# A change to a kernel

A Trainium2 kernel in raw Bass. Each change is traced through the code before it is run; then its result is given, and at the end why.

## The inputs

From the reference program:

~~~python
D_MODEL = 1024
BATCH = 1
SEQ = 256
DEPTH = 2
ROPE_THETA = 500000.0
NORM_EPS = 1e-6
QBLOCK = 128
N_BRANCH = 3
MLA_HEADS = 8
MLA_NOPE = 64
MLA_ROPE = 32
MLA_V = 64
MLA_Q_RANK = 384
MLA_KV_RANK = 256
HEAD_DIM = 64
PARTIAL_ROT_DIM = HEAD_DIM // 4
DIL_CONFIGS = ((128, 1), (512, 4), (2048, 16))
DIL_GROUPS = len(DIL_CONFIGS)
DIL_HEADS = 6
DIFF_HEADS = 4
D_FF = 2816
CONV_WIDTH = 3
GATE_COLS = N_BRANCH * D_MODEL
MLA_COLS = MLA_Q_RANK + MLA_KV_RANK + MLA_ROPE
DIL_COLS = DIL_GROUPS * 3 * DIL_HEADS * HEAD_DIM
DIFF_COLS = 3 * DIFF_HEADS * 2 * HEAD_DIM
IN_COLS = GATE_COLS + MLA_COLS + DIL_COLS + DIFF_COLS
SPLITS = [GATE_COLS, GATE_COLS + MLA_COLS, GATE_COLS + MLA_COLS + DIL_COLS]
MLA_OUT = MLA_HEADS * MLA_V
DIL_OUT = DIL_HEADS * HEAD_DIM
DIFF_OUT = DIFF_HEADS * 2 * HEAD_DIM
kernel_name = 'hybrid_mla_dilated_diff_encoder'
_drawn_inputs = setup_inputs
def setup_inputs(seed: int = 0) -> dict:
    key = jax.random.key(seed)
    ks = jax.random.split(key, 24)
    f32 = jnp.float32
    def nrm(k, shape, scale):
        return jax.random.normal(k, shape, f32) * scale
    def gain(k, n):
        return 1.0 + 0.02 * jax.random.normal(k, (DEPTH, n), f32)
    x = jax.random.normal(ks[0], (BATCH, SEQ, D_MODEL), f32)
    positions = jnp.arange(SEQ, dtype=jnp.int32)[None, :] + jax.random.randint(ks[1], (BATCH, 1), 0, 1024, dtype=jnp.int32)
    return {
        'x': x,
        'positions': positions,
        'attn_pre_norm': gain(ks[2], D_MODEL),
        'w_in': nrm(ks[3], (DEPTH, D_MODEL, IN_COLS), D_MODEL ** -0.5),
        'mla_q_norm': gain(ks[4], MLA_Q_RANK),
        'mla_w_uq': nrm(ks[5], (DEPTH, MLA_Q_RANK, MLA_HEADS * (MLA_NOPE + MLA_ROPE)), MLA_Q_RANK ** -0.5),
        'mla_kv_norm': gain(ks[6], MLA_KV_RANK),
        'mla_w_ukv': nrm(ks[7], (DEPTH, MLA_KV_RANK, MLA_HEADS * (MLA_NOPE + MLA_V)), MLA_KV_RANK ** -0.5),
        'diff_lambda': nrm(ks[8], (DEPTH, 4, HEAD_DIM), 0.1),
        'diff_subln': gain(ks[9], 2 * HEAD_DIM),
        'w_branch_mla': nrm(ks[10], (DEPTH, MLA_OUT, D_MODEL), MLA_OUT ** -0.5),
        'w_branch_dil': nrm(ks[11], (DEPTH, DIL_OUT, D_MODEL), DIL_OUT ** -0.5),
        'w_branch_diff': nrm(ks[12], (DEPTH, DIFF_OUT, D_MODEL), DIFF_OUT ** -0.5),
        'w_out': nrm(ks[13], (DEPTH, D_MODEL, D_MODEL), D_MODEL ** -0.5),
        'attn_post_norm': gain(ks[14], D_MODEL),
        'ffn_pre_norm': gain(ks[15], D_MODEL),
        'w_up': nrm(ks[16], (DEPTH, D_MODEL, 2 * D_FF), D_MODEL ** -0.5),
        'ffn_conv': nrm(ks[17], (DEPTH, CONV_WIDTH, 2 * D_FF), CONV_WIDTH ** -0.5),
        'w_down': nrm(ks[18], (DEPTH, D_FF, D_MODEL), D_FF ** -0.5),
        'ffn_post_norm': gain(ks[19], D_MODEL),
    }
def setup_inputs(seed=0):
    import zlib
    import numpy as np
    out = dict(_drawn_inputs(seed))
    spreads = {}
    factors = {'mla_q_norm': 8.0,
     'mla_kv_norm': 8.0,
     'ffn_post_norm': 3.623,
     'diff_lambda': 3.863,
     'diff_subln': 8.0}
    for name, (base, spread) in spreads.items():
        noise = np.random.default_rng([zlib.crc32(name.encode()), seed]).standard_normal(out[name].shape)
        drawn = base * np.exp(spread * noise) if base else spread * noise
        out[name] = __import__('jax').numpy.asarray(drawn.astype(out[name].dtype))
    for name, factor in factors.items():
        out[name] = (out[name] * factor).astype(out[name].dtype)
    return out
~~~

## The kernel

This version passes the check below. Parts that the changes do not touch are left out, as marked.

~~~python
from contextlib import ExitStack
import math
import numpy as np
import concourse.bass as bass
from concourse import mybir
F32 = mybir.dt.float32
F32R = mybir.dt.float32r
BF16 = mybir.dt.bfloat16
I32 = mybir.dt.int32
ALU = mybir.AluOpType
ACT = mybir.ActivationFunctionType
AX = mybir.AxisListType
P = 128
D = 1024
SEQ = 256
DEPTH = 2
NT = SEQ // P
KD = D // P
EPS = 1e-6
MLA_H, NOPE, ROPE, MLA_V = 8, 64, 32, 64
QK_M = NOPE + ROPE
# ... lines 22 to 25 left out
D_FF = 2816
FT = D_FF // P
MLA0 = 3 * D
DIL0 = MLA0 + MLA_COLS
DIFF0 = DIL0 + DIL_G * 3 * DIL_H * HD
MLA_SCALE = float(QK_M) ** -0.5
SCALE = float(HD) ** -0.5
MASKED = -(2.0 ** 100)
# ... lines 34 to 40 stand in the diff
NU = D_FF // 256
def plan_pieces():
    pieces = []
    for c in range(2):
        pieces += [("mla", c, k, 4, 336) for k in (0, 4)]
    pieces += [("diff", 0, k, 4, 512) for k in (0, 4)]
    pieces += [("diff", 1, 0, 4, 512), ("uq", 0, 0, 3, 384), ("diff", 1, 4, 4, 512), ("uq", 1, 0, 3, 384)]
    pieces += [("diff", 2, 0, 4, 512), ("ukv", 0, 0, 2, 512), ("diff", 2, 4, 4, 512), ("ukv", 1, 0, 2, 512)]
# ... lines 49 to 63 left out
PIECES = plan_pieces()
NPIECE = len(PIECES)
OUT0 = PIECES.index(("out", 0, 0, 4, 512))
UP0 = PIECES.index(("up", 0, 0, 8, 256))
# ... lines 68 to 70 left out
def staged_by(n):
    kind, c, k0, nk, _ = PIECES[n]
    if kind in ("uq", "ukv") or (k0 + nk == 8 and ((kind == "diff" and c < 2) or (kind == "dil" and c % 3 < 2))):
# ... lines 74 to 78 left out
def plan_steps():
# ... lines 80 to 129 left out
    s.append(("tp", 26))
    w()
    s.append(("tp", 27))
    w()
    s.append(("pv", 10))
    while n < PIECES.index(("out", 0, 0, 4, 512)):
        w()
# ... lines 137 to 143 stand in the diff
    return s
STEPS = plan_steps()
T_ORDER = [x for x in STEPS if x[0] in ("tq", "tp", "td")]
T_OF = {x: n for n, x in enumerate(T_ORDER)}
# ... lines 148 to 150 left out
def plan_tiles():
    tiles, first = [], {}
    for n, (kind, c, k0, nk, cols) in enumerate(PIECES):
# ... lines 154 to 157 left out
        first[n] = len(tiles)
# ... lines 159 to 162 left out
TILES, FIRST_TILE = plan_tiles()
NTILE = len(TILES)
assert NTILE % NB == 0
BY_DVE = ("bmla", "bdiff", "bdil", "out", "down")
# ... lines 167 to 175 left out
    kind, c = TILES[m][0:2]
    return max(n for n, x in enumerate(PIECES) if x[0] == kind and (kind == "down" or x[1] == c))
DONE_ORDER = sorted(range(NTILE), key=lambda m: (completing_piece(m), m))
def full_count(m):
    return sum(1 for x in DONE_ORDER[:DONE_ORDER.index(m) + 1] if x not in GROUP_END)
def emptied(n):
    who = "dve" if TILES[n][0] in BY_DVE else "act"
    if TILES[n][0] in ("out", "down"):
# ... lines 184 to 189 stand in the diff
          if kind in ("uq", "ukv") or (kind == "diff" and c < 2) or (kind == "dil" and c % 3 < 2)]
STAGE_OF = {n: s for s, n in enumerate(STAGED)}
# ... lines 192 to 200 stand in the diff
    out, rest = [], 2 * math.pi
    for _ in range(3):
        e = math.floor(math.log2(rest))
        q = 2.0 ** (e - 7)
        c = math.floor(rest / q) * q
        out.append(c)
# ... lines 207 to 210 left out
def build_trunk(nc, a, out):
    with ExitStack() as ctx:
        def sb(name, shape, dt=F32, scope=ctx):
            return scope.enter_context(nc.sbuf_tensor(name, shape, dt))
        def sem(name):
            return ctx.enter_context(nc.semaphore(name))
        sb("pad_512", [P, 96])
        x = sb("x_rows", [P, NT, D])
        hT_hi = sb("hT_hi", [P, KD, SEQ], F32R)
        hT_lo = sb("hT_lo", [P, KD, SEQ], F32R)
# ... lines 221 to 223 left out
        post_gain = sb("post_gain", [P, D])
        ident = sb("ident", [P, P])
# ... lines 226 to 228 left out
        par_all = sb("par_all", [P, DEPTH, NPAR])
# ... lines 230 to 232 left out
        minus_half = sb("minus_half", [P, 1])
# ... lines 234 to 236 left out
        mean_squares = sb("mean_squares", [P, 6])
        roots = sb("roots", [P, 6])
        sb("pad_512_b", [P, 32])
        with ExitStack() as one:
# ... lines 241 to 244 left out
            mla_seq = sb("mla_seq", [P, NT, 704], scope=one)
# ... lines 246 to 255 left out
        with ExitStack() as two:
# ... lines 257 to 260 left out
            merged = sb("merged", [P, NT, D], scope=two)
            sb("pad_merged", [P, 256], scope=two)
            sb("pad_two", [P, NT * DIL_G * 384 + SRING * 512], scope=two)
            xn = sb("x_normed", [P, NT, D], scope=two)
# ... lines 265 to 286 left out
        bank = [ctx.enter_context(nc.psum_tensor(f"bank{i}", [P, 512], F32)) for i in range(8)]
# ... lines 288 to 295 left out
        ss = small[:, 0:8]
# ... lines 297 to 305 left out
        raw_landed = [sem(f"raw_landed{i}") for i in range(RING)]
        hi_done, lo_done, piece_used = sem("hi_done"), sem("lo_done"), sem("piece_used")
        tile_full, tile_emptied_act, tile_emptied_dve = sem("tile_full"), sem("tile_emptied_act"), sem("tile_emptied_dve")
        roped = sem("roped")
        turn_full, turn_hi, turn_emptied = sem("turn_full"), sem("turn_hi"), sem("turn_emptied")
        t_full, t_emptied = sem("t_full"), sem("t_emptied")
        score_full, max_done, exp_done, probs_ready = sem("score_full"), sem("max_done"), sem("exp_done"), sem("probs_ready")
        o_full, o_hi, o_emptied = sem("o_full"), sem("o_hi"), sem("o_emptied")
        diff_rows, diff_hi, diff_lo = sem("diff_rows"), sem("diff_hi"), sem("diff_lo")
        squares, rstd_done = sem("squares"), sem("rstd_done")
        ffn_squares, xn_done = sem("ffn_squares"), sem("xn_done")
# ... lines 317 to 323 stand in the diff
        gelu_done, g_ready, g_hi_done, g_lo_done = sem("gelu_done"), sem("g_ready"), sem("g_hi_done"), sem("g_lo_done")
        gain_landed = sem("gain_landed")
        x_landed = sem("x_landed")
        positions_landed, parameters_landed, par_turned = sem("positions_landed"), sem("parameters_landed"), sem("par_turned")
        attn_gain_landed = sem("attn_gain_landed")
        lambda_landed = sem("lambda_landed")
        ident_ready, distance_ready, class_ready, masks_ready = sem("ident_ready"), sem("distance_ready"), sem("class_ready"), sem("masks_ready")
        angles, tables, lam_sums, lam_exps = sem("angles"), sem("tables"), sem("lam_sums"), sem("lam_exps")
        seeded = sem("seeded")
        par_ready, out_landed = sem("par_ready"), sem("out_landed")
        slot_claimed, key_claimed = sem("slot_claimed"), sem("key_claimed")
# ... lines 335 to 339 left out
        def weight_source(l, kind, c, k0, nk, cols):
            if kind in ("mla", "diff", "dil", "gate"):
                c0 = {"mla": MLA0 + 336 * c, "diff": DIFF0 + 512 * c, "dil": DIL0 + 384 * c, "gate": 512 * c}[kind]
                src = a["w_in"]
            elif kind == "uq":
                src, c0 = a["mla_w_uq"], 384 * c
            elif kind == "ukv":
                src, c0 = a["mla_w_ukv"], 512 * c
            elif kind in ("bmla", "bdil", "bdiff"):
                src, c0 = a["w_branch_" + kind[1:]], 0
            elif kind == "out":
                src, c0 = a["w_out"], 512 * c
            elif kind == "up":
                src, c0 = a["w_up"], (c % 2) * D_FF + 256 * (c // 2)
            else:
                src, c0, k0 = a["w_down"], 0, 2 * c
            view = src.rearrange("l (k p) n -> l p k n", p=P)
            return view[l, :, k0:k0 + nk, c0:c0 + cols]
        def cut(buf, n):
            nk, cols = PIECES[n][3:5]
            return buf[:, n % RING, 0:nk * cols].rearrange("p (k n) -> p k n", k=nk)
        def own_order(cols):
            return cols.rearrange("p (j r) -> p r j", r=4)
        def by_class(cols):
            return cols.rearrange("p (r j) -> p r j", r=4)
        def own_order2(cols):
            return cols.rearrange("p (c j r) -> p c r j", c=2, r=4)
        def by_class2(cols):
            return cols.rearrange("p (c r j) -> p c r j", c=2, r=4)
        def class_rows(dram):
            view = dram[0].rearrange("(j r) d -> r j d", r=4)
            return [(slice(64 * (r % 2), 64 * (r % 2) + 64), r // 2, view[r]) for r in range(4)]
        def wait_tile(eng, l, m):
            if m in GROUP_END:
# ... lines 374 to 379 stand in the diff
                    s = slice(h * 512, h * 512 + 512)
                    part, t_of, dst = class_rows(out)[2 * t + r_odd]
                    eng.wait_ge(x_ready, X_START + 8 * DEPTH - 4 + 2 * t + h + 1)
                    eng.dma_start(dst[:, s], x[part, t_of, s]).then_inc(out_landed, 16)
# ... lines 384 to 403 left out
        def _(pool):
# ... lines 405 to 415 left out
            for t in range(NT):
                for h in range(2):
# ... lines 418 to 424 left out
                    pool.drain()
            for t in range(NT):
                for g in range(2):
                    c0 = SEQ + P * g
                    nc.gpsimd.memset(mask[0:64, t, c0 + 64:c0 + 128], MASKED)
                    pool.drain()
                    nc.gpsimd.memset(mask[64:128, t, c0:c0 + 64], MASKED)
                    pool.drain()
            def rope(view, heads, first, half, t):
                step = 16 // half
                xr = view[:, :, first:first + 2 * half].rearrange("p h (s f) -> p h s f", s=2)
                shape = [P, heads, 2, half]
                c = cosT[:, t, ::step].rearrange("p (a b f) -> p a b f", a=1, b=1).broadcast_to(shape)
                s = sinT[:, t, ::step].rearrange("p (a b f) -> p a b f", a=1, b=1).broadcast_to(shape)
                n = heads * 2 * half
                ca = rope_a[:, 0:n].rearrange("p (h s f) -> p h s f", h=heads, s=2)
                sa = rope_b[:, 0:n].rearrange("p (h s f) -> p h s f", h=heads, s=2)
                nc.gpsimd.tensor_tensor(ca, xr, c, ALU.mult)
                nc.gpsimd.tensor_tensor(sa, xr, s, ALU.mult)
# ... lines 444 to 449 stand in the diff
                pool.drain()
                nc.gpsimd.tensor_tensor(half_rstd, rstd_attn, half[:].broadcast_to([P, 2]), ALU.mult).then_inc(rstd_done, 1)
                if l == 0:
                    pool.wait_ge(class_ready, 1)
                    for t in range(NT):
                        nc.gpsimd.tensor_tensor(mask[:, t, 384:512], mask[:, t, 384:512], other_class, ALU.add)
                    pool.drain().then_inc(masks_ready, 1)
# ... lines 457 to 459 left out
                for n in DONE_ORDER:
                    kind, c, _, t = TILES[n]
                    if kind == "mla" and c == 1:
                        pool.drain()
                        pool.wait_ge(tile_emptied_act, l * N_ACT + emptied(n)[1])
                        rope(mla_seq[:, t:t + 1, 640:672], 1, 0, 16, t)
                        if t == NT - 1:
                            pool.drain()
                            pool.wait_ge(latent_means, l + 1)
                            nc.gpsimd.tensor_tensor(inverse_roots[:, 0:4], mean_eps[:, 0:4], minus_half[:].broadcast_to([P, 4]), ALU.pow).then_inc(latent_roots, 1)
                    if n not in STAGE_OF:
                        continue
                    pool.drain()
# ... lines 473 to 476 left out
                    elif kind == "ukv":
                        pool.sem_inc(key_claimed, 1)
                        kr = mla_seq[:, t:t + 1, 640:672].broadcast_to([P, 4, ROPE])
                        nc.gpsimd.tensor_copy(st[:, 0:384].rearrange("p (h w) -> p h w", h=4)[:, :, NOPE:QK_M], kr).then_inc(roped, 1)
                    elif kind == "diff":
                        rope(st.rearrange("p (h w) -> p h w", h=8), 8, 0, 8, t).then_inc(roped, 1)
                    else:
# ... lines 484 to 492 stand in the diff
            act.dma_start(*gain_rows(*GAINS[0])).then_inc(attn_gain_landed, 16)
            positions = a["positions"][0, :].rearrange("(j t h) -> h j t", t=NT, h=2)
            for h in range(2):
                act.dma_start(pos_i[64 * h:64 * h + 64, :], positions[h], allow_slow_non_contiguous=True).then_inc(positions_landed, 16)
# ... lines 497 to 505 left out
            def split_hi(l, n):
                nk, cols = PIECES[n][3:5]
                act.wait_ge(raw_landed[n % RING], (l * (NPIECE // RING) + (n // RING + 1)) * 16)
                act.wait_ge(piece_used, l * NPIECE + (n + 1))
                nc.scalar.activation(w_hi[:, n % RING, 0:nk * cols], raw[:, n % RING, 0:nk * cols], ACT.Copy).then_inc(hi_done, 1)
            def empty_tile(l, n):
# ... lines 512 to 515 left out
                src = bank[n % NB]
                wait_tile(act, l, n)
                if n in STAGE_OF:
# ... lines 519 to 521 left out
                    dst = stage[:, s % SRING, :]
# ... lines 523 to 541 left out
            def empty_t(l, key):
# ... lines 543 to 546 left out
                if what == "tq":
                    kind, c, h, t = TILES[STAGED[i]]
                    rows = slice(t * P, (t + 1) * P)
                    if kind == "uq" or kind == "ukv":
                        dst = (mla_qT if kind == "uq" else mla_kT)[0:QK_M, 4 * c:4 * c + 4, rows]
                        nc.scalar.activation(dst, T_BANK[0:QK_M, :].rearrange("p (h q) -> p h q", h=4), ACT.Copy,
                                             scale=MLA_SCALE if kind == "uq" else 1.0).then_inc(t_emptied, 1)
                    elif kind == "diff":
                        dst = (diff_qT if c == 0 else diff_kT)[:, :, rows]
                        nc.scalar.activation(dst, T_BANK[:].rearrange("p (h q) -> p h q", h=4), ACT.Copy,
                                             scale=SCALE if c == 0 else 1.0).then_inc(t_emptied, 1)
                    else:
                        dst = (dil_qT if c % 3 == 0 else dil_kT)[:, :, c // 3, rows]
                        nc.scalar.activation(dst, T_BANK[:, 0:384].rearrange("p (h q) -> p h q", h=3), ACT.Copy,
                                             scale=SCALE if c % 3 == 0 else 1.0).then_inc(t_emptied, 1)
                elif what == "tp":
# ... lines 563 to 565 left out
                    else:
                        pair, qt, part = dil_place(i)
# ... lines 568 to 575 left out
                    else:
                        nc.scalar.activation(probsT[:, slot, :, qt * P:qt * P + P], T_BANK[:].rearrange("p (b q) -> p b q", b=4),
                                             ACT.Copy).then_inc(t_emptied, 1)
                else:
                    nc.scalar.activation(diff_o[:, i, :], T_BANK[:], ACT.Copy, scale=par_all[:, l, G_SUB:G_SUB + 1]).then_inc(t_emptied, 1)
                    act.wait_ge(t_emptied, BASE + l * NTB + (n + 1))
                    nc.scalar.activation(diff_oT[:, 0, :, i * P:i * P + P], diff_o[:, i, :].rearrange("p (h q) -> p h q", h=4),
                                         ACT.Copy).then_inc(diff_hi, 1)
            def empty_turn(l, what):
# ... lines 585 to 588 left out
                for b, (k0, nk) in enumerate(TURN_BANKS[what]):
                    m = TURN_BEFORE[what] + b
                    if what == "attn" and l == 0 and b == 1:
                        split_hi(l, 0)
                    if what == "attn" and l == 0 and b == 3:
                        split_hi(l, 1)
                    act.wait_ge(turn_full, l * NTURN + (m + 1))
                    src = bank[4 + b]
                    if what == "merged":
# ... lines 598 to 610 stand in the diff
                act.wait_ge(x_ready, X_START + l * 8)
                for t in range(NT):
                    last = nc.scalar.activation(xn[:, t, :], x[:, t, :], ACT.Square, scale=1.0 / 32, accum_out=ss[:, 2 * t:2 * t + 1])
                last.then_inc(squares, 1)
            def post_square(l, which, t, h):
                wait_tile(act, l, post_tile(which, t, h))
                nc.scalar.activation(xn[:, t, h * 512:h * 512 + 512], bank[post_tile(which, t, h) % NB][:], ACT.Square, scale=1.0 / 32,
                                     accum_out=ss[:, 4 + 2 * t + h:5 + 2 * t + h]).then_inc(post_squares, 1)
            def pre_square(l, t):
                for h in range(2):
# ... lines 621 to 632 stand in the diff
                for step in STEPS:
                    what = step[0]
                    if what == "pre":
                        if l:
                            split_hi(l, 1)
                        pre_attn(l)
                    elif what == "tables" and l == 0:
                        rope_tables()
                    elif what == "lambda":
                        act.dma_start(post_gain[:], a["attn_post_norm"][l, :].partition_broadcast(P)).then_inc(gain_landed, 16)
                        if l == 0:
# ... lines 644 to 659 stand in the diff
                                post_square(l, 1, t, h)
                    elif what == "latent":
                        for t in range(NT):
                            act.wait_ge(tile_emptied_act, l * N_ACT + 4)
                            nc.scalar.activation(xn[:, t, 0:Q_RANK], mla_seq[:, t, 0:Q_RANK], ACT.Square,
                                                 accum_out=ss[:, 2 * t:2 * t + 1])
                            nc.scalar.activation(xn[:, t, 512:512 + KV_RANK], mla_seq[:, t, Q_RANK:Q_RANK + KV_RANK], ACT.Square,
                                                 accum_out=ss[:, 2 * t + 1:2 * t + 2]).then_inc(lat_squares, 1)
# ... lines 668 to 695 left out
                    elif what == "w":
                        n = step[1]
                        kind, c, k0, nk, cols = PIECES[n]
# ... lines 699 to 703 left out
                        if kind == "up":
# ... lines 705 to 708 left out
                            for j in range(2):
                                ch = 22 * b + 2 * u + j
                                last = nc.scalar.activation(conv[:, u % 2, b, j * SEQ:(j + 1) * SEQ],
                                                            bank[4 + c % 4][:, j * SEQ:(j + 1) * SEQ], ACT.Copy,
                                                            scale=par_all[:, l, 44 + ch:45 + ch])
# ... lines 714 to 727 left out
        def _(dve):
# ... lines 729 to 785 left out
            def lambda_parameters():
# ... lines 787 to 790 left out
                dve.drain()
            def split_lo(l, n):
                nk, cols = PIECES[n][3:5]
                s = slice(0, nk * cols)
                dve.wait_ge(hi_done, l * NPIECE + (n + 1))
                V.tensor_tensor(w_lo[:, n % RING, s], raw[:, n % RING, s], w_hi[:, n % RING, s].bitcast(F32), ALU.subtract).then_inc(lo_done, 1)
            def empty_turn(l, what):
                for b, (k0, nk) in enumerate(TURN_BANKS[what]):
                    m = TURN_BEFORE[what] + b
                    if what == "attn" and l == 0 and b == 1:
                        split_lo(l, 0)
                    if what == "attn" and l == 0 and b == 3:
                        split_lo(l, 1)
                    dve.wait_ge(turn_hi, l * NTURN + (m + 1))
                    src = bank[4 + b]
                    if what == "merged":
                        last = V.scalar_tensor_tensor(out=hT_lo[:, k0:k0 + 2, :], in0=src[:].rearrange("p (k q) -> p k q", k=2), scalar=0.5,
# ... lines 808 to 821 stand in the diff
                    dve.wait_ge(t_full, l * NTB + (T_OF[("tp", 2 * p - 1)] + 1))
                    if p == 8:
                        dve.wait_ge(masks_ready, 1)
                for i in (2 * p, 2 * p + 1):
# ... lines 826 to 830 left out
                    else:
                        qt = dil_place(i)[1]
                        V.tensor_tensor_reduce(out=probs[:, b, :], in0=S_BANK[b][:], in1=mask[:, qt, :], scale=-1.0, scalar=3.0e38,
                                               op0=ALU.add, op1=ALU.min, accum_out=negmax[:, 2 * b:2 * b + 1]).then_inc(max_done, 1)
            def normalise(l, i):
# ... lines 836 to 839 left out
                dve.drain()
# ... lines 841 to 858 left out
            def empty_o(l, g):
# ... lines 860 to 866 left out
                else:
                    pair = g - 8
                    dve.wait_ge(o_hi, l * 7 + (5 + pair))
                    V.tensor_tensor(dil_oT[:, pair, 1, :], O_BANK[:, 0:SEQ], dil_oT[:, pair, 0, :].bitcast(F32), ALU.subtract).then_inc(o_emptied, 1)
                if 4 <= g < 8:
                    h = g - 4
                    dve.drain()
                    cols = diff_o[:, :, h * P:(h + 1) * P]
                    squares_of = head_squares[:].rearrange("p (t d) -> p t d", t=NT)
                    V.tensor_tensor(squares_of, cols, cols, ALU.mult)
                    dve.drain()
                    V.tensor_reduce(ss[:, h:8:4], squares_of, AX.X, ALU.add)
                if g == 7:
                    dve.drain()
                    V.tensor_scalar(mean_eps[:, 0:8], ss[:, 0:8], 1.0 / P, EPS, ALU.mult, ALU.add).then_inc(head_means, 1)
            def normalise_heads(l):
                dve.wait_ge(head_roots, l + 1)
                for t in range(NT):
                    rows = diff_o[:, t, :].rearrange("p (h d) -> p h d", h=4)
                    V.tensor_tensor(rows, rows, inverse_roots[:, 4 * t:4 * t + 4].rearrange("p (h o) -> p h o", o=1).broadcast_to([P, 4, P]),
                                    ALU.mult).then_inc(diff_rows, 1)
# ... lines 888 to 901 stand in the diff
                j = ROOT[which, t]
                dve.drain()
                dve.wait_ge(roots_ready, l * 6 + (j + 1))
                for h in range(2):
                    s = slice(h * 512, h * 512 + 512)
                    V.scalar_tensor_tensor(out=x[:, t, s], in0=post_scratch(which, t)[:, s], scalar=roots[:, j:j + 1], in1=x[:, t, s],
                                           op0=ALU.mult, op1=ALU.add).then_inc(x_ready, 1)
            def empty_branch(l, n):
                kind = PIECES[n][0]
                f = first_of(n)
                for m in range(f, f + 4):
                    h, t = TILES[m][2:4]
                    s = slice(h * 512, h * 512 + 512)
                    g0 = {"bmla": 0, "bdil": D, "bdiff": 2 * D}[kind] + h * 512
                    wait_tile(dve, l, m)
                    if kind == "bmla":
                        V.scalar_tensor_tensor(out=merged[:, t, s], in0=gates[:, t, g0:g0 + 512], scalar=1.0, in1=bank[m % NB][:],
                                               op0=ALU.add, op1=ALU.mult).then_inc(tile_emptied_dve, 1)
                    else:
# ... lines 921 to 923 left out
                        dve.drain()
# ... lines 925 to 927 left out
            for l in range(DEPTH):
                if l:
                    split_lo(l, 0)
                for step in STEPS:
# ... lines 932 to 939 left out
                    elif what == "params" and l == 0:
                        other_parameters()
                    elif what == "lambda" and l == 0:
                        lambda_sums()
# ... lines 944 to 970 stand in the diff
                        V.tensor_scalar(mean_eps[:, 0:4:2], ss[:, 0:4:2], 1.0 / Q_RANK, EPS, ALU.mult, ALU.add)
                        V.tensor_scalar(mean_eps[:, 1:4:2], ss[:, 1:4:2], 1.0 / KV_RANK, EPS, ALU.mult, ALU.add)
                        dve.drain().then_inc(latent_means, 1)
                        dve.wait_ge(latent_roots, l + 1)
                        for t in range(NT):
                            for j, (c0, n) in enumerate(((0, Q_RANK), (Q_RANK, KV_RANK))):
                                last = V.tensor_scalar(mla_seq[:, t, c0:c0 + n], mla_seq[:, t, c0:c0 + n], inverse_roots[:, 2 * t + j:2 * t + j + 1], None, ALU.mult)
# ... lines 978 to 992 left out
                    elif what == "w":
                        n = step[1]
                        kind, c, k0, nk, cols = PIECES[n]
# ... lines 996 to 1003 left out
                        elif kind == "up":
                            u, b = c // 2, c % 2
                            dve.wait_ge(conv_mid, l * 2 * NU + (c + 1))
                            for j in range(2):
                                ch = 22 * b + 2 * u + j
                                o = j * SEQ
                                cv, src = conv[:, u % 2, b, :], bank[4 + c % 4]
# ... lines 1011 to 1027 left out
        def _(pe):
            PE = nc.tensor
            pe.sem_inc(piece_used, RING)
            pe.wait_ge(ident_ready, 1)
            def keep_clock(steps, into):
                for _ in range(steps):
                    PE.transpose(into, ident[:], ident[:])
# ... lines 1035 to 1052 left out
            def rows(hi, lo, k, t):
                return hi[:, k, t * P:(t + 1) * P], lo[:, k, t * P:(t + 1) * P]
            def lhs_of(kind, c, k, t):
# ... lines 1056 to 1059 left out
                if kind == "ukv":
                    return rows(latT_hi, latT_lo, 3 + k, t)
                if kind == "bmla":
                    return mla_oT[:, k, 0, t * P:(t + 1) * P], mla_oT[:, k, 1, t * P:(t + 1) * P]
                if kind == "bdiff":
                    return diff_oT[:, 0, k, t * P:(t + 1) * P], diff_oT[:, 1, k, t * P:(t + 1) * P]
                if kind == "bdil":
                    return dil_oT[:, k, 0, t * P:(t + 1) * P], dil_oT[:, k, 1, t * P:(t + 1) * P]
# ... lines 1068 to 1074 stand in the diff
                pe.wait_ge(turn_emptied, l * NTURN + (TURN_BEFORE[what] + kk // 2 + 1))
            def use_first(n):
                hi, lo = cut(w_hi, n), cut(w_lo, n)
                k0, cols = PIECES[n][2], PIECES[n][4]
                left = [(k0 + k, t) for k in range(4) for t in range(NT)]
                if n == 0:
                    pe.wait_ge(hi_done, 1)
                    for kk, t in left[0:4]:
                        wait_turned(0, "mla", 0, kk)
# ... lines 1084 to 1092 left out
                for kk, t in left:
                    wait_turned(0, "mla", 0, kk)
# ... lines 1095 to 1098 left out
            def use_piece(l, n):
# ... lines 1100 to 1102 left out
                kind, c, k0, nk, cols = PIECES[n]
# ... lines 1104 to 1106 left out
                hi, lo = cut(w_hi, n), cut(w_lo, n)
                pe.wait_ge(lo_done, l * NPIECE + (n + 1 + RING))
                if kind == "up":
                    u, b = c // 2, c % 2
                    if c >= 4:
# ... lines 1112 to 1119 stand in the diff
                    last.then_inc(piece_used, 1)
                    return
                halves = 2 if cols == 1024 else 1
                width = cols // halves
# ... lines 1124 to 1130 left out
                if kind == "bmla" or kind == "bdil":
                    pe.wait_ge(o_emptied, BASE + l * NPV + (4 if kind == "bmla" else NPV))
                if kind == "bdiff":
                    pe.wait_ge(diff_lo, l * 2 + 2)
                for m in range(f, f + NT * halves):
                    h, t = TILES[m][2:4]
                    if start:
                        if m >= NB:
                            who, count = emptied(m - NB)
# ... lines 1140 to 1145 left out
                    for part in parts:
                        hi, lo = cut(w_hi, part), cut(w_lo, part)
# ... lines 1148 to 1159 left out
            def turn(l, what):
# ... lines 1161 to 1163 left out
                else:
                    pe.wait_ge(turn_emptied, l * NTURN + before)
# ... lines 1166 to 1168 left out
                if what == "merged":
                    pe.wait_ge(o_emptied, BASE + l * NPV + NPV)
                    pe.wait_ge(t_emptied, BASE + l * NTB + NTB)
# ... lines 1172 to 1176 left out
                for b, t in order:
                    k0, nk = banks[b]
                    h = b // 2
                    if b == 0 and what in WAITS and (l or what != "attn"):
                        keep_clock(WAITS[what][t], bank[7][:, 3 * P:4 * P])
                    if b % 2 == 0:
# ... lines 1183 to 1193 stand in the diff
                    if t == NT - 1:
# ... lines 1195 to 1200 stand in the diff
                if key == ("tq", 0):
                    pe.wait_ge(turn_emptied, l * NTURN + 7)
                return t_bank(n)
            def wait_heads(l, i):
                if i < 8:
                    need = [("uq", i // 4), ("ukv", i // 4)]
# ... lines 1207 to 1211 left out
                pe.wait_ge(t_emptied, BASE + l * NTB + (last + 1))
            def scores(l, p):
# ... lines 1214 to 1235 left out
                else:
                    pair, qt = dil_place(2 * p)[0:2]
                    q = slice(qt * P, qt * P + P)
                    for g in range(DIL_G):
                        cols = slice(0, SEQ) if g == 0 else slice(P + g * P, 2 * P + g * P)
# ... lines 1241 to 1246 left out
            def products(l, g):
# ... lines 1248 to 1265 left out
                else:
                    pair = g - 8
# ... lines 1268 to 1280 left out
            for l in range(DEPTH):
                for step in STEPS:
                    what = step[0]
                    if what == "turn":
# ... lines 1285 to 1290 stand in the diff
                        scores(l, step[1])
                    elif what == "pv":
                        products(l, step[1])
                    elif what == "tq":
                        s = step[1]
                        T_BANK = wait_t(l, step)
# ... lines 1297 to 1306 left out
                    elif what == "tp":
                        i = step[1]
                        T_BANK = wait_t(l, step)
# ... lines 1310 to 1320 left out
ROOT = {key: j for j, key in enumerate(((0, 0), ("pre", 0), (0, 1), ("pre", 1), (1, 0), (1, 1)))}
def post_tile(which, t, h):
    return NTILE - 4 + 2 * t + h if which else NTILE - 8 + 2 * h + t
def first_of(n):
    kind, c = PIECES[n][0:2]
# ... lines 1326 to 1346 left out
~~~

## The check

Each version is built for the chip and then run in the instruction-level simulator with its race detector on. The run must end, and the outputs must be finite and agree with the reference within bounds. A version can fail by a data race, a semaphore race, a deadlock, NaN or inf, wrong values, a read of memory that it has not written, or a refusal by the build. The simulator fills memory that was never written with NaN and refuses most reads of bytes that still belong to an earlier tile.

## Change 1, to the kernel above

~~~diff
--- before.py
+++ after.py
@@ -34,7 +34,8 @@
 NB = 4
 X_START = 4
 BASE = 1
-WAITS = {"attn": (4, 14, 22), "ffn": (12, 24, 6)}
+WAITS = {"attn": (4, 14, 22)}
+MID_WAIT = 24
 WARM_UP = 12
 WARM_UP_LOAD = 14
 RING = 3
@@ -137,7 +138,7 @@
     s.append(("turn", "merged"))
     for _ in range(4):
         w()
-    s += [("mid",), ("turn", "ffn")]
+    s.append(("mid",))
     while n < NPIECE:
         w()
     s.append(("end",))
@@ -184,6 +185,8 @@
         while n + 1 < NTILE and TILES[n + 1][0] == TILES[n][0]:
             n += 1
     return who, sum(1 for m in DONE_ORDER[:DONE_ORDER.index(n) + 1] if (TILES[m][0] in BY_DVE) == (who == "dve"))
+def emptied_by_dve(m):
+    return sum(1 for x in DONE_ORDER[:DONE_ORDER.index(m) + 1] if TILES[x][0] in BY_DVE)
 N_DVE = sum(1 for x in TILES if x[0] in BY_DVE)
 N_ACT = NTILE - N_DVE
 STAGED = [n for n, (kind, c, h, t) in ((n, TILES[n]) for n in DONE_ORDER)
@@ -192,9 +195,12 @@
 NSTAGE = len(STAGED)
 SRING = 4
 TURN_BANKS = {"attn": [(0, 2), (2, 2), (4, 2), (6, 2)], "merged": [(0, 2), (2, 2), (4, 2), (6, 2)],
-              "ffn": [(0, 2), (2, 2), (4, 2), (6, 2)], "latent": [(0, 2), (2, 2), (4, 1)]}
+              "latent": [(0, 2), (2, 2), (4, 1)]}
 TURN_BEFORE = {"attn": 0, "latent": 4, "merged": 7, "ffn": 11}
-NTURN = 15
+NTURN = 19
+FFN_FULL = [(t, pair) for t in range(NT) for pair in range(4)]
+FFN_HI = FFN_FULL
+FFN_LO = [(0, 0), (0, 1), (1, 0), (1, 1), (0, 2), (1, 2), (0, 3), (1, 3)]
 NPAR = 3 * FT * 2 + 22 + 1
 PRE_A, PRE_F, G_Q, G_KV, G_SUB, LAM = 132, 140, 148, 151, 153, 154
 def pieces_2pi():
@@ -317,7 +323,7 @@
         lat_squares, lat_normed = sem("lat_squares"), sem("lat_normed")
         attn_means, latent_means, latent_roots = sem("attn_means"), sem("latent_means"), sem("latent_roots")
         head_means, head_roots = sem("head_means"), sem("head_roots")
-        means_ready, roots_ready = sem("means_ready"), sem("roots_ready")
+        roots_ready = sem("roots_ready")
         merged_ready = sem("merged_ready")
         post_squares, x_ready = sem("post_squares"), sem("x_ready")
         conv_mid, conv_done = sem("conv_mid"), sem("conv_done")
@@ -374,6 +380,10 @@
                 eng.wait_ge(piece_used, l * NPIECE + (RING + GROUP_END[m] + 1))
             else:
                 eng.wait_ge(tile_full, l * NFULL + full_count(m))
+        def turned_bank(t, k):
+            return bank[((0, 1, 6, 7), (2, 3, 0, 1))[t][k // 2]][:, (k % 2) * P:(k % 2 + 1) * P]
+        def tile_tokens(cols, t):
+            return cols.rearrange("p (j r) -> p j r", r=4)[:, :, 2 * t:2 * t + 2]
         def store_rows(eng, r_odd):
             for t in range(NT):
                 for h in range(2):
@@ -444,6 +454,14 @@
                 pool.drain()
                 nc.gpsimd.tensor_tensor(xr[:, :, 0, :], ca[:, :, 0, :], sa[:, :, 1, :], ALU.subtract)
                 return nc.gpsimd.tensor_tensor(xr[:, :, 1, :], ca[:, :, 1, :], sa[:, :, 0, :], ALU.add)
+            def root(l, key, squared, count, first):
+                j = ROOT[key]
+                pool.wait_ge(squared, count - 1)
+                nc.gpsimd.tensor_scalar(mean_squares[:, j:j + 1], ss[:, first:first + 1], EPS, None, ALU.add)
+                pool.wait_ge(squared, count)
+                pool.drain()
+                nc.gpsimd.scalar_tensor_tensor(out=roots[:, j:j + 1], in0=ss[:, first + 1:first + 2], scalar=mean_squares[:, j:j + 1],
+                                               in1=minus_half[:], op0=ALU.add, op1=ALU.pow).then_inc(roots_ready, 1)
             for l in range(DEPTH):
                 pool.wait_ge(attn_means, l + 1)
                 nc.gpsimd.tensor_tensor(rstd_attn, mean_eps[:, 0:2], minus_half[:].broadcast_to([P, 2]), ALU.pow)
@@ -484,9 +502,11 @@
                         rope(st[:, 0:384].rearrange("p (h w) -> p h w", h=6), 6, 0, 8, t).then_inc(roped, 1)
                 pool.wait_ge(head_means, l + 1)
                 nc.gpsimd.tensor_tensor(inverse_roots[:, 0:8], mean_eps[:, 0:8], minus_half[:].broadcast_to([P, 8]), ALU.pow).then_inc(head_roots, 1)
-                for j in range(6):
-                    pool.wait_ge(means_ready, l * 6 + (j + 1))
-                    nc.gpsimd.tensor_tensor(roots[:, j:j + 1], mean_squares[:, j:j + 1], minus_half[:], ALU.pow).then_inc(roots_ready, 1)
+                for t in range(NT):
+                    root(l, (0, t), post_squares, l * 8 + (t + 3), 4 + 2 * t)
+                    root(l, ("pre", t), ffn_squares, l * 2 * NT + (2 * t + 2), 2 * t)
+                for t in range(NT):
+                    root(l, (1, t), post_squares, l * 8 + (4 + 2 * t + 2), 4 + 2 * t)
         @block.scalar
         def _(act):
             act.sem_inc(t_emptied, BASE)
@@ -598,13 +618,17 @@
                         last = nc.scalar.activation(hT_hi[:, k0:k0 + 2, :], src[:].rearrange("p (k q) -> p k q", k=2), ACT.Copy, scale=0.5)
                     else:
                         dst = latT_hi if what == "latent" else hT_hi
-                        g0 = {"attn": PRE_A, "ffn": PRE_F, "latent": G_Q}[what]
+                        g0 = {"attn": PRE_A, "latent": G_Q}[what]
                         for k in range(nk):
-                            col, from_bank = dst[:, k0 + k, :], src[:, k * SEQ:(k + 1) * SEQ]
-                            if what == "ffn":
-                                col, from_bank = own_order(col), by_class(from_bank)
-                            last = nc.scalar.activation(col, from_bank, ACT.Copy,
+                            last = nc.scalar.activation(dst[:, k0 + k, :], src[:, k * SEQ:(k + 1) * SEQ], ACT.Copy,
                                                         scale=par_all[:, l, g0 + k0 + k:g0 + k0 + k + 1])
+                    last.then_inc(turn_hi, 1)
+            def ffn_hi(l, t, pairs):
+                for pair in pairs:
+                    act.wait_ge(turn_full, l * NTURN + (TURN_BEFORE["ffn"] + FFN_FULL.index((t, pair)) + 1))
+                    for k in (2 * pair, 2 * pair + 1):
+                        last = nc.scalar.activation(tile_tokens(hT_hi[:, k, :], t), turned_bank(t, k).rearrange("p (h j) -> p j h", h=2), ACT.Copy,
+                                                    scale=par_all[:, l, PRE_F + k:PRE_F + k + 1])
                     last.then_inc(turn_hi, 1)
             def pre_attn(l):
                 act.wait_ge(x_landed, 16 * 4)
@@ -621,12 +645,7 @@
                     act.wait_ge(x_ready, l * 8 + (X_START + 2 * t + h + 1))
                     last = nc.scalar.activation(xn[:, t, h * 512:h * 512 + 512], x[:, t, h * 512:h * 512 + 512], ACT.Square, scale=1.0 / 32,
                                                 accum_out=ss[:, 2 * t + h:2 * t + h + 1])
-                last.then_inc(ffn_squares, 1)
-            def pre_scale(l, t):
-                act.wait_ge(roots_ready, l * 6 + (ROOT["pre", t] + 1))
-                for h in range(2):
-                    s = slice(h * 512, h * 512 + 512)
-                    nc.scalar.activation(xn[:, t, s], x[:, t, s], ACT.Copy, scale=roots[:, ROOT["pre", t]:ROOT["pre", t] + 1]).then_inc(xn_done, 1)
+                    last.then_inc(ffn_squares, 1)
             for l in range(DEPTH):
                 if l:
                     split_hi(l, 0)
@@ -644,16 +663,16 @@
                             lambda_exps()
                     elif what == "turn":
                         empty_turn(l, step[1])
-                        if step[1] == "ffn":
-                            split_hi(l, UP0 + 1)
                     elif what == "mid":
                         post_square(l, 0, 0, 1)
                         pre_square(l, 0)
                         post_square(l, 0, 1, 1)
-                        pre_scale(l, 0)
+                        ffn_hi(l, 0, (0, 1))
                         pre_square(l, 1)
+                        ffn_hi(l, 0, (2, 3))
+                        ffn_hi(l, 1, range(4))
                         act.dma_start(post_gain[:], a["ffn_post_norm"][l, :].partition_broadcast(P)).then_inc(gain_landed, 16)
-                        pre_scale(l, 1)
+                        split_hi(l, UP0 + 1)
                     elif what == "end":
                         for t in range(NT):
                             for h in range(2):
@@ -808,14 +827,25 @@
                                                       in1=hT_hi[:, k0:k0 + 2, :].bitcast(F32), op0=ALU.mult, op1=ALU.subtract)
                     else:
                         hi, lo = (latT_hi, latT_lo) if what == "latent" else (hT_hi, hT_lo)
-                        g0 = {"attn": PRE_A, "ffn": PRE_F, "latent": G_Q}[what]
+                        g0 = {"attn": PRE_A, "latent": G_Q}[what]
                         for k in range(nk):
-                            lo_k, hi_k, from_bank = lo[:, k0 + k, :], hi[:, k0 + k, :].bitcast(F32), src[:, k * SEQ:(k + 1) * SEQ]
-                            if what == "ffn":
-                                lo_k, hi_k, from_bank = own_order(lo_k), own_order(hi_k), by_class(from_bank)
-                            last = V.scalar_tensor_tensor(out=lo_k, in0=from_bank, scalar=par_all[:, l, g0 + k0 + k:g0 + k0 + k + 1],
-                                                          in1=hi_k, op0=ALU.mult, op1=ALU.subtract)
+                            last = V.scalar_tensor_tensor(out=lo[:, k0 + k, :], in0=src[:, k * SEQ:(k + 1) * SEQ],
+                                                          scalar=par_all[:, l, g0 + k0 + k:g0 + k0 + k + 1],
+                                                          in1=hi[:, k0 + k, :].bitcast(F32), op0=ALU.mult, op1=ALU.subtract)
                     last.then_inc(turn_emptied, 1)
+            def ffn_lo(l, t, pair):
+                dve.wait_ge(turn_hi, l * NTURN + (TURN_BEFORE["ffn"] + FFN_HI.index((t, pair)) + 1))
+                for k in (2 * pair, 2 * pair + 1):
+                    last = V.scalar_tensor_tensor(out=tile_tokens(hT_lo[:, k, :], t), in0=turned_bank(t, k).rearrange("p (h j) -> p j h", h=2),
+                                                  scalar=par_all[:, l, PRE_F + k:PRE_F + k + 1],
+                                                  in1=tile_tokens(hT_hi[:, k, :], t).bitcast(F32), op0=ALU.mult, op1=ALU.subtract)
+                last.then_inc(turn_emptied, 1)
+            def pre_scale(l, t):
+                j = ROOT["pre", t]
+                dve.wait_ge(roots_ready, l * 6 + (j + 1))
+                for h in range(2):
+                    s = slice(h * 512, h * 512 + 512)
+                    V.tensor_scalar(xn[:, t, s], x[:, t, s], roots[:, j:j + 1], None, ALU.mult).then_inc(xn_done, 1)
             def negmax_of(l, p):
                 if p >= 8:
                     dve.wait_ge(score_full, l * 28 + (2 * p + 2))
@@ -888,14 +918,15 @@
             def pre_attn(l):
                 dve.wait_ge(squares, l + 1)
                 V.tensor_scalar(mean_eps[:, 0:2], ss[:, 0:4:2], EPS, None, ALU.add).then_inc(attn_means, 1)
-            def mean(key, first):
-                V.tensor_scalar(mean_squares[:, ROOT[key]:ROOT[key] + 1], ss[:, first:first + 1], ss[:, first + 1:first + 2], EPS,
-                                ALU.add, ALU.add).then_inc(means_ready, 1)
-            def post_gained(l, which, t, h):
+            def gained(which, t, h):
                 m = post_tile(which, t, h)
                 s = slice(h * 512, h * 512 + 512)
+                return V.tensor_tensor(post_scratch(which, t)[:, s], bank[m % NB][:], post_gain[:, s], ALU.mult)
+            def squares_of_half(l, which, t, h):
                 dve.wait_ge(post_squares, l * 8 + (which * 4 + (2 * t if which else t + h) + h + 1))
-                V.tensor_tensor(post_scratch(which, t)[:, s], bank[m % NB][:], post_gain[:, s], ALU.mult).then_inc(tile_emptied_dve, 1)
+            def post_gained(l, which, t, h):
+                squares_of_half(l, which, t, h)
+                gained(which, t, h).then_inc(tile_emptied_dve, 1)
             def post_scratch(which, t):
                 return square_ffn[:] if which else merged[:, t, :]
             def post_add(l, which, t):
@@ -944,27 +975,28 @@
                         lambda_parameters()
                     elif what == "turn":
                         empty_turn(l, step[1])
-                        if step[1] == "ffn":
-                            split_lo(l, UP0 + 1)
                         if step[1] == "merged":
                             split_lo(l, OUT0 + 1)
                     elif what == "mid":
                         for t in range(NT):
-                            dve.wait_ge(post_squares, l * 8 + (t + 3))
-                            mean((0, t), 4 + 2 * t)
-                            post_gained(l, 0, t, 1)
+                            wait_tile(dve, l, post_tile(0, t, 1))
+                            gained(0, t, 1).then_inc(tile_emptied_dve, 1)
                             post_add(l, 0, t)
-                            dve.wait_ge(ffn_squares, l * NT + (t + 1))
-                            mean(("pre", t), 2 * t)
+                            if t == 1:
+                                ffn_lo(l, 0, 0)
+                                ffn_lo(l, 0, 1)
+                            pre_scale(l, t)
+                        for t, pair in FFN_LO[2:]:
+                            ffn_lo(l, t, pair)
+                        split_lo(l, UP0 + 1)
                     elif what == "end":
                         for t in range(NT):
                             dve.drain()
                             if t == 0:
                                 dve.wait_ge(gain_landed, (l * 2 + 2) * 16)
                             post_gained(l, 1, t, 0)
-                            dve.wait_ge(post_squares, l * 8 + (4 + 2 * t + 2))
-                            mean((1, t), 4 + 2 * t)
-                            post_gained(l, 1, t, 1)
+                            wait_tile(dve, l, post_tile(1, t, 1))
+                            gained(1, t, 1).then_inc(tile_emptied_dve, 1)
                             post_add(l, 1, t)
                     elif what == "latent":
                         dve.wait_ge(lat_squares, l * 2 + 2)
@@ -1068,7 +1100,7 @@
                 u = c
                 return g_hi[:, u % 2, k * SEQ + t * P:k * SEQ + t * P + P], g_lo[:, u % 2, k * SEQ + t * P:k * SEQ + t * P + P]
             def wait_turned(l, kind, c, k):
-                what = {"mla": "attn", "uq": "latent", "ukv": "latent", "out": "merged", "up": "ffn"}.get(kind)
+                what = {"mla": "attn", "uq": "latent", "ukv": "latent", "out": "merged"}.get(kind)
                 if what is None or c != 0:
                     return
                 kk = k + 3 if kind == "ukv" else k
@@ -1112,8 +1144,9 @@
                         pe.wait_ge(conv_done, BASE + l * 2 * NU + (c - 3))
                     for j in range(2):
                         for k in range(8):
-                            if j == 0:
-                                wait_turned(l, kind, c, k)
+                            if c == 0 and j == 0 and k % 2 == 0:
+                                last_of = max(FFN_LO.index((t, k // 2)) for t in range(NT))
+                                pe.wait_ge(turn_emptied, l * NTURN + (TURN_BEFORE["ffn"] + last_of + 1))
                             last = passes(bank[4 + c % 4][:, j * SEQ:(j + 1) * SEQ],
                                           (hi[:, k, j * P:(j + 1) * P], lo[:, k, j * P:(j + 1) * P]),
                                           hT_hi[:, k, :], hT_lo[:, k, :], k == 0, k == 7)
@@ -1183,11 +1216,9 @@
                         if what == "attn":
                             pe.wait_ge(x_landed, 16 * 4)
                             pe.wait_ge(x_ready, l * 8 + (2 * t + h + 1))
-                        elif what == "ffn":
-                            pe.wait_ge(xn_done, l * 4 + (2 * t + h + 1))
                         elif what == "merged":
                             pe.wait_ge(merged_ready, l * 4 + (2 * h + t + 1))
-                    rows = {"latent": mla_seq, "merged": merged, "attn": x, "ffn": xn}[what]
+                    rows = {"latent": mla_seq, "merged": merged, "attn": x}[what]
                     for k in range(nk):
                         last = PE.transpose(bank[4 + b][:, k * SEQ + t * P:k * SEQ + t * P + P],
                                             rows[:, t, (k0 + k) * P:(k0 + k + 1) * P], ident[:])
@@ -1195,6 +1226,16 @@
                         last.then_inc(turn_full, 1)
                 if what in WAITS and (l or what != "attn"):
                     keep_clock(WAITS[what][NT], bank[3][:, 0:P])
+            def turn_ffn(l, t):
+                pe.wait_ge(tile_emptied_dve, BASE + l * N_DVE + emptied_by_dve(post_tile(0, 1, t)))
+                for k in range(KD):
+                    if k % 4 == 0:
+                        pe.wait_ge(xn_done, l * 4 + (2 * t + k // 4 + 1))
+                    if t == 1 and k in (4, 6):
+                        pe.wait_ge(turn_emptied, l * NTURN + (TURN_BEFORE["ffn"] + FFN_LO.index((0, k // 2 - 2)) + 1))
+                    last = PE.transpose(turned_bank(t, k), xn[:, t, k * P:(k + 1) * P], ident[:])
+                    if k % 2 == 1:
+                        last.then_inc(turn_full, 1)
             def wait_t(l, key):
                 n = T_OF[key]
                 pe.wait_ge(t_emptied, BASE + l * NTB + (max(n - 1, 0) if n < N_EARLY else n))
@@ -1285,6 +1326,10 @@
                         turn(l, step[1])
                     elif what == "params" and l == 0:
                         turn_parameters()
+                    elif what == "mid":
+                        turn_ffn(l, 0)
+                        keep_clock(MID_WAIT, bank[5][:, 0:P])
+                        turn_ffn(l, 1)
                     elif what == "w":
                         use_piece(l, step[1])
                     elif what == "score":
~~~

### Trace

**1. Inventory, in diff order.**
- Constants: `WAITS` loses "ffn", `MID_WAIT = 24` is new, and the `("turn","ffn")` step is removed.
- `emptied_by_dve(m)` is new. `TURN_BANKS` loses "ffn", `NTURN` goes 15 to 19, and `FFN_FULL`, `FFN_HI` and `FFN_LO` are new.
- `means_ready` is removed. `turned_bank` uses banks 0,1,6,7 (t=0) and 2,3,0,1 (t=1). `tile_tokens` is new.
- Pool: `root` reads `ss` and writes `mean_squares` and `roots`.
- Scalar: `ffn_hi` is added, `pre_scale` is removed, and `ffn_squares` increments per half.
- Vector: `ffn_lo` and `pre_scale` are added. `gained` for half 1 no longer waits on `post_squares`.
- Tensor: `turn_ffn`, keep_clock into bank 5, and new `turn_emptied` waits for "up".

**2. Turn counts.** Attn 4, latent 3 and merged 4 make 11. `turn_ffn` increments `turn_full` at k=1,3,5,7 for each t, which is 8, so 19 = `NTURN`. ScalarE adds 2+2+4 = 8 to `turn_hi`, and VectorE adds 2+6 = 8 to `turn_emptied`. Layer 1 therefore starts at 19 on all three. The older waits, `+7` and `TURN_BEFORE[what]`, keep their bases.

**3. Orders against index lists.** ScalarE runs (0,0),(0,1),(0,2),(0,3),(1,0)..(1,3), which is `FFN_FULL`. VectorE runs (0,0),(0,1), then `FFN_LO[2:]`, which is `FFN_LO`. "up" c=0 waits 11+3, 11+4, 11+6, 11+8 for pairs 0 to 3, each being the later of the two t entries. Each `ffn_lo` waited on `turn_hi` first, so those waits cover `hT_hi` too.

**4. Roots on the Pool engine.** Is any `ss` column read early?
- (0,0) waits `post_squares` 2, then 3, and reads ss[4] (square 1) and ss[5] (square 3).
- (0,1) waits 3, then 4, and reads ss[6] (square 2) and ss[7] (square 4).
- ("pre",t) waits `ffn_squares` 4l+2t+1, then +2. `pre_square` now increments once per half, which gives 4 per layer.
- (1,t) waits 8l+4+2t+1, then +2. The "end" squares run t then h, counts 5 to 8.

`roots_ready` rises in the order (0,0), pre0, (0,1), pre1, (1,0), (1,1), matching `ROOT`. `pool.drain()` stands between writing `mean_squares` and its use as scalar. The arithmetic is (second + (first + EPS))^-0.5, as before but for the grouping of the sum. All operands are SBUF columns. The Trainium skill does not say whether this engine accepts `scalar_tensor_tensor` with `pow`; the passing code uses `pow` there through `tensor_tensor`.

**5. Can "mid" deadlock?** With layer 0 values:
- VectorE reads tile (0,1), then `post_add` needs root 1 from `post_squares` 3, which is ScalarE's first mid action.
- `x_ready` then releases `pre_square(0)`, then root 2, then `pre_scale(0)` gives `xn_done` 1,2. TensorE turns t=0.
- ScalarE has issued `post_square(0,1,1)` before `ffn_hi`, so root 3 comes and `post_add(0,1)` completes.
- VectorE `ffn_lo(0,0)` needs `turn_hi` 12, supplied by `ffn_hi(0,(0,1))`, which needs only t=0.
- ScalarE next runs `pre_square(1)`, whose `x_ready` already exists. Root 4, `pre_scale(1)` and `turn_ffn(1)` follow.

No edge points backwards.

**6. The `BASE` in `turn_ffn`.** It waits `tile_emptied_dve` at `BASE + l*N_DVE + emptied_by_dve(...)`. If that semaphore had no initial increment, the t=1 wait would need a "down" tile and would hang. The initial increment is in left-out lines. The printed `tile_emptied_act` waits have no `BASE`, so they do not decide the VectorE one. Nothing printed contradicts an increment, so no failure can be derived here. The count itself is right: every out and down tile still increments once, in `DONE_ORDER`.

**7. Banks 0 and 1 at t=0.** `NTILE % 4 == 0`, so `post_tile(0,t,h)` is bank 2h+t. `turn_ffn(0)` waits for tile (t=1,h=0), bank 1; bank 0 precedes it in `DONE_ORDER`. `post_gained` waits on `post_squares`, so a half-0 release through it covers ScalarE's reads as well. Its call for half 0 is left out.

**8. Banks 2 and 3 at t=1.** The half-1 release no longer implies that ScalarE finished squaring. Could TensorE overwrite bank 2 or 3 under that read? Before its first write `turn_ffn(1)` also waits `xn_done` 4l+3. That needs root pre1, which the Pool engine makes after `post_squares` 8l+4, so both squares are complete. For banks 0 and 1 again, `k in (4, 6)` waits `turn_emptied` +1 and +2, the VectorE releases of (0,0) and (0,1).

**9. Banks 6, 7 and 5.** These last held merged turns; "out" c=0 waited all four of them through `wait_turned`. The "up" pieces writing banks 5 to 7 follow c=0, which waits all eight `ffn_lo`.

**10. Unordered reads of one bank.** `gained(0,t,1)` waits only for `wait_tile`, as does ScalarE's `post_square(0,t,1)`. Both read bank 2, then bank 3, possibly together, and the "end" step has the same pattern. The Trainium skill's PSUM page states that two engines on one bank and quadrant collide, reads against reads included. On silicon this is a real hazard. Between two reads the data need no order, so it fails the check only if the detector counts read pairs. No printed line decides that.

**11. SBUF reuse.**
- `pre_scale(t)` writes `xn` after both `pre_square` halves, and reads `x` after `ffn_squares`, which follows `x_ready`.
- `ffn_hi` overwrites `hT_hi` after the out matmuls: its `turn_full` sits on a later transpose, and TensorE matmuls complete in program order.
- The new `post_gain` DMA follows `ffn_hi(1)`, hence `xn_done`, hence every `gained(0,...)`.
- `square_ffn` keeps its drains.
- Could t=1 writes to `hT_hi` hit t=0 reads? Tokens 4j+{0,1} and 4j+{2,3} are disjoint bytes.

**12. Layout.** The class is r = 2t+h, from `class_rows`. The bank columns are (h j), written to token 4j+2t+h. Both views have shape [P,64,2]. This equals the old `own_order`/`by_class` pair.

**13. `UP0 + 1` splits.** They move from the removed turn to the end of "mid" on both engines, still ahead of the up steps, and keep their `piece_used` and `hi_done` waits.

**14. Weighing.** Counts, orders and write hazards close. The riskiest new access is the write to bank 2 in `turn_ffn(1)`, closed by `pe.wait_ge(xn_done, l * 4 + (2 * t + k // 4 + 1))`. What remains is the read-read overlap of step 10, the unseen initial increment of step 6 and the operand form of step 4. The forecast is a pass, with a bank conflict as the main alternative.

Verdict before the run: it passes the check (chance of passing: 62 in 100).

### Result

The version was refused by the build.

~~~text
ValueError: I-840: Engine Pool is invalid for TensorScalarPtr instruction. Must be DVE. A scalar_tensor_tensor runs only on the Vector engine (DVE), and the compiler refuses the program. Use nc.vector.scalar_tensor_tensor
  line 1389, in kernel: build_trunk(nc, args, out)
  line 413, in build_trunk: @block.gpsimd
  line 506, in _: root(l, (0, t), post_squares, l * 8 + (t + 3), 4 + 2 * t)
  line 463, in root: nc.gpsimd.scalar_tensor_tensor(out=roots[:, j:j + 1], in0=ss[:, first + 1:first + 2], scalar=mean_squares[:, j:j + 1],
~~~

## Trying a fix

Step 4 left open whether the Pool engine takes `scalar_tensor_tensor` with `pow`; the message settles it: the build refuses I-840, the call inside `root`, a TensorScalarPtr instruction that must run on the DVE. A repair keeps `root` on Pool with `tensor_tensor`, the form already used there for `pow`.

~~~diff
--- before.py
+++ after.py
@@ -461,6 +461,7 @@
                 pool.wait_ge(squared, count)
                 pool.drain()
-                nc.gpsimd.scalar_tensor_tensor(out=roots[:, j:j + 1], in0=ss[:, first + 1:first + 2], scalar=mean_squares[:, j:j + 1],
-                                               in1=minus_half[:], op0=ALU.add, op1=ALU.pow).then_inc(roots_ready, 1)
+                nc.gpsimd.tensor_tensor(mean_squares[:, j:j + 1], ss[:, first + 1:first + 2], mean_squares[:, j:j + 1], ALU.add)
+                pool.drain()
+                nc.gpsimd.tensor_tensor(roots[:, j:j + 1], mean_squares[:, j:j + 1], minus_half[:], ALU.pow).then_inc(roots_ready, 1)
             for l in range(DEPTH):
                 pool.wait_ge(attn_means, l + 1)
~~~

Both new instructions are plain `tensor_tensor` calls, with the sum kept in the same column and a drain before `pow` reads it. `roots_ready` still rises once per root, on the last instruction. The `tensor_scalar` above was emitted before the refusal, so its form was not refused at that point. The remaining risk lies in what the refusal hid: the concurrent bank reads of step 10 and the interleaved `tile_tokens` accesses. A pass is more likely than not. Chance of passing: 73 in 100.

The patched version failed with a data race.

~~~text
PsumBankConflict: PSUM bank conflict (core 0): Activation READ(bank2) and the earlier DVE READ(bank2) both use PSUM bank 2, partitions 0-31, and nothing orders them: the earlier instruction is DVE instruction #286 and engine Activation is only synchronized with DVE instructions through #282. Two engines may not access one 2048-byte PSUM bank within the same 32-partition quadrant at the same time, reads included and whether or not their bytes overlap (here partitions 0-127 on DVE and 0-127 on Activation): the bank is one single-ported RAM per partition and the hardware does not arbitrate. On trn2 the NEFF runs to completion and NRT reports TRAINIUM_NC_ERROR_TYPE_PSUM_COLLISION (NRT_EXEC_COMPLETED_WITH_ERR, code 1004), a colliding read can return corrupted data and a colliding Activation or DVE write is mostly dropped; measured for every pairing of a PE write, an Activation read or write and a DVE read or write in one block, clean across quadrants and across banks. Order the two with a semaphore wait, or put them on different banks. (neuron-cc's scheduler fences such pairs, in a pass c
~~~

### A second try, on top of the first

The build refusal is gone, and the fault it hid, the one step 10 of the trace raised, now shows. The message, cut at its end, names an Activation read of bank 2 and an earlier DVE read of it, DVE instruction #286, with Activation synchronized only through #282; reads count. `post_tile(0, 0, 1)` lies in bank 2. `gained(0, t, 1)` and `post_square(l, 0, t, 1)` both wait only for that tile to be full, so neither follows the other. The change set this off by replacing the `post_squares` wait with `wait_tile`. A repair can make one read follow the other. `post_gained` waits for count t + 3 in "mid" and 4 + 2t + 2 in "end", exactly that half's square. The "end" step has the same slip and is mended too; reversing the order would delay the squares behind VectorE.

~~~diff
--- before.py
+++ after.py
@@ -981,6 +981,5 @@
                     elif what == "mid":
                         for t in range(NT):
-                            wait_tile(dve, l, post_tile(0, t, 1))
-                            gained(0, t, 1).then_inc(tile_emptied_dve, 1)
+                            post_gained(l, 0, t, 1)
                             post_add(l, 0, t)
                             if t == 1:
@@ -997,6 +996,5 @@
                                 dve.wait_ge(gain_landed, (l * 2 + 2) * 16)
                             post_gained(l, 1, t, 0)
-                            wait_tile(dve, l, post_tile(1, t, 1))
-                            gained(1, t, 1).then_inc(tile_emptied_dve, 1)
+                            post_gained(l, 1, t, 1)
                             post_add(l, 1, t)
                     elif what == "latent":
~~~

Each VectorE read of a half-1 bank now follows ScalarE's square of it, and the release to TensorE covers both reads. No cycle arises: `post_square(l, 0, 1, 1)` needs only `pre_square(l, 0)` before it, which needs the `x_ready` of t = 0, already issued by VectorE. Each tile still increments `tile_emptied_dve` once. The remaining risk is a later fault in the turned banks or the interleaved token columns, whose orders hold on paper. A pass is likely. Chance of passing: 77 in 100.

The patched version passed the check.

The run confirms both repairs together for the check; it was not on a chip. The patch cures both faults and gives up the overlap in which VectorE multiplied a half while ScalarE squared it. The roots stay on Pool. The "end" edit was not tested alone, so the run does not prove that the check needed it. In the second forecast, "needs only `pre_square(l, 0)`" is too narrow: `post_square` also runs `wait_tile(act, ...)`.

## Why change 1 failed

Two rules decide the case. By the build's message, a `scalar_tensor_tensor` belongs to the Vector engine alone; before the change, Pool only raised a sum that VectorE's `mean` had formed. By the PSUM page cited in step 10, two engines may not read one bank and quadrant at the same time. Before the change, the `post_squares` wait in front of each half-1 multiply kept VectorE behind ScalarE.

On a chip. The build refuses this version, so no program exists and nothing reaches a chip.

The trace in hindsight. Step 4 reached the very instruction and then leaned on the passing code's `pow` through `tensor_tensor`. That shows the ALU operation is accepted on Pool in a `tensor_tensor`, but says nothing about another instruction form. Step 14 listed the form as open and still ranked a bank conflict as the main alternative.

The printed code held a warning, though no proof: in the version before the change, every printed `scalar_tensor_tensor` is a `V.` call, while the printed arithmetic on `nc.gpsimd` is `tensor_tensor`. The engine was new for this form.

Step 10 found the second fault and named the hazard correctly, but left its weight to whether the detector counts read pairs. Its sentence that between two reads the data need no order is false for one PSUM bank and quadrant, where a colliding read can return corrupted data. The second run shows that it does. A read pair that is a hazard on silicon should have lowered the chance of passing further. The recounts of turns, orders and roots in steps 2 to 4 hold.

To carry over. When a change moves arithmetic to another engine, check each instruction form against that engine, apart from the ALU operation: `pow` accepted in a GpSimd `tensor_tensor` did not make a GpSimd `scalar_tensor_tensor` legal. When a change drops a wait, ask also whether it kept two engines' accesses, reads included, to one PSUM bank and 32-partition quadrant apart.
